# A change to a kernel

A Trainium2 kernel in Tile. Each change is traced through the code before it is run; then its result is given, and at the end why.

## The inputs

From the reference program:

~~~python
D_MODEL = 1024
BATCH = 1
SEQ = 2048
DEPTH = 1
CTX_LEN = 256
GRID_W = 64
CHUNK = 128
ROWS_PER_CHUNK = CHUNK // GRID_W
GM_HEADS = 8
GM_HEAD_DIM = 128
GM_WIDTH = GM_HEADS * GM_HEAD_DIM
SSD_HEADS = 16
SSD_HEAD_DIM = 64
SSD_WIDTH = SSD_HEADS * SSD_HEAD_DIM
SSD_STATE = 128
SSD_GROUPS = 2
SSD_HPG = SSD_HEADS // SSD_GROUPS
SSD_CONV = 5
SSD_CHUNK = 128
CONV_CH = SSD_WIDTH + 2 * SSD_GROUPS * SSD_STATE
SSD_IN_WIDTH = SSD_WIDTH + CONV_CH + 2 * SSD_HEADS
MIX_WIDTH = GM_WIDTH + SSD_WIDTH
IN_WIDTH = 2 * GM_WIDTH + SSD_IN_WIDTH
FFN_HIDDEN = -(-8 * D_MODEL // (3 * 256)) * 256
N_MOD = 6
EPS = 1e-6
kernel_name = "hybrid_gmlp_ssd_dit_block"
_first_inputs = setup_inputs
_narrow_inputs = setup_inputs
~~~

The reference program's inputs, by name, type and shape:

~~~text
x: float32 [1, 2048, 1024]
c: float32 [1, 1024]
ctx: float32 [1, 256, 1024]
c_ctx: float32 [1024]
w_ada: float32 [1, 1024, 6144]
b_ada: float32 [1, 6144]
norm1_w: float32 [1, 1024]
w_in: float32 [1, 1024, 4640]
gm_norm_w: float32 [1, 1024]
gm_ws: float32 [1, 8, 128, 128]
gm_bs: float32 [1, 8, 128]
conv_w: float32 [1, 5, 1536]
conv_b: float32 [1, 1536]
ssd_A_log: float32 [1, 2, 16]
ssd_dt_bias: float32 [1, 2, 16]
ssd_D: float32 [1, 16]
ssd_norm_w: float32 [1, 1024]
w_out: float32 [1, 2048, 1024]
norm2_w: float32 [1, 1024]
ffn_w13: float32 [1, 1024, 5632]
ffn_w2: float32 [1, 2816, 1024]
final_norm_w: float32 [1024]
~~~

## The kernel

This version passes the check below. Parts that the changes do not touch are left out, as marked.

~~~python
from contextlib import ExitStack
import concourse.bass as bass
import concourse.tile as tile
from concourse import bass_utils, mybir
from concourse._compat import with_exitstack
F32 = mybir.dt.float32
F32R = mybir.dt.float32r
I32 = mybir.dt.int32
AF = mybir.ActivationFunctionType
ALU = mybir.AluOpType
PSUM = bass.MemoryType.PSUM
P = 128
D = 1024
KT = D // P
SEQ = 2048
CTX = 256
NCH = SEQ // P
NCC = CTX // P
TB = 512
BLK = 1024
NH = 16
HD = 64
# ... lines 23 to 29 stand in the diff
NREC = 2
NX = 8
PRE = 3
NWP = 6
SIDE = 2.74
ADA0 = 4
NSK = 2
MOD1 = (1, 0, 1, 1, 0, 1, 1, 1)
XBC_ORDER = (8, 10, 9, 11, 0, 1, 2, 3, 4, 5, 6, 7)
HID = 2816
NJ = HID // P
EPS = 1e-6
GELU_C = 0.7978845608028654
GELU_A = 0.044715
U_XBC = 0
U_U = U_XBC + 12
U_V = U_U + 8
U_Z = U_V + 8
U_O = U_Z + 8
U_F = U_O + 16
N_UNITS = U_F + 3 * NJ
V_BADA = 0
V_N1 = 48
V_N2 = 56
V_FN = 64
V_SN = 72
V_GN = 80
V_CB = 88
V_CW = 100
V_N = V_CW + 60
C_LE = 0
C_GT = 128
C_GE = 256
C_LT = 384
C_ID = 512
C_N = 640
R_X = 0
R_B = 512
R_C = 640
R_WF = 768
R_WB = 896
R_N = 1024
@with_exitstack
def kernel_body(ctx: ExitStack, tc: tile.TileContext, xT, ctxp, cc, crow, wad1, wad2, vecs, rows,
                             gmb, wall, wdt, gmw, csts, outT, dbg=None):
    nc = tc.nc
# ... lines 76 to 89 stand in the diff
        return tpa.tile([P, 520], F32, name="tma", tag="tma")
    tmp = tma
    def xin():
        return xi.tile([P, 520], F32, name="xin", tag="xin")
    def sml():
        return sp.tile([P, 64], F32, name="sml", tag="sml")
    def mmp():
        return psm.tile([P, TB], F32, name="mmp", tag="mmp")
    def smp():
        return pss.tile([P, TB], F32, name="smp", tag="smp")
    def actt():
        return ap_.tile([P, 2, TB], F32R, name="actt", tag="actt")
    def bc(ap, n):
        return ap.broadcast_to(list(ap.shape[:-1]) + [n])
    rec = [[tc.dram_tile([4 if i < 4 else 2, P, R_N], F32, name=f"rec{i}{g}") for g in range(2)] for i in range(5)]
    fscr = [tc.dram_tile([1, 4 * 32 * P], F32, name=f"fscr{i}") for i in range(4)]
    hscr = [tc.dram_tile([P, D], F32, name=f"hscr{i}") for i in range(NCH)]
    zscr = [tc.dram_tile([P, D], F32, name=f"zscr{i}") for i in range(NCH)]
    mscr = [tc.dram_tile([P, SEQ], F32, name=f"mscr{i}") for i in range(8)]
    gmscr = [tc.dram_tile([P, SEQ], F32, name=f"gmscr{i}") for i in range(8)]
    sscr = [tc.dram_tile([D, TB], F32, name=f"sscr{i}") for i in range(4)]
    rscr = [tc.dram_tile([1, TB], F32, name=f"rscr{i}") for i in range(4)]
# ... lines 112 to 117 stand in the diff
    vec = keep.tile([P, V_N], F32, name="vec")
    ident = keep.tile([P, P], F32, name="ident")
    ones = keep.tile([P, P], F32, name="ones")
    V.memset(ones, 1.0)
    eps_t = keep.tile([P, 1], F32, name="eps_t")
    V.memset(eps_t, EPS)
    m_sb = keep.tile([P, 48, 2], F32, name="m_sb")
    a1 = keep.tile([P, KT, 2], F32, name="a1")
    a2 = keep.tile([P, KT], F32, name="a2")
    sc_t = keep.tile([P, KT, 2], F32, name="sc_t")
    S.activation(sc_t, cc_sb, AF.Tanh, scale=0.5)
    V.scalar_tensor_tensor(out=sc_t, in0=sc_t, scalar=1.0, in1=cc_sb, op0=ALU.add, op1=ALU.mult)
    def ada_load(n):
        for _ in range(n):
            w = actt().bitcast(F32).rearrange("p a b -> p (a b)")
            DMA.dma_start(w, wad1[len(ada_w)])
            ada_w.append(w)
    def ada_mm(nb, rs):
        pr = mmp()
        for k in range(KT):
            PE.matmul(pr[0:2, :], lhsT=sc_t[:, k, :], rhs=ada_w[nb * 4 + k // 2][:, (k % 2) * TB:(k % 2 + 1) * TB], start=(k == 0), stop=(k == KT - 1))
        r = tmp()
        V.tensor_scalar(out=r[0:2, :TB], in0=pr[0:2, :], scalar1=0.5, scalar2=None, op0=ALU.mult)
        rs.append(r)
    def ada_fin(rs):
        pt = smp()
        for i in range(16):
            PE.transpose(out=pt[:, 2 * i:2 * i + 2], in_=rs[i // 4][0:2, (i % 4) * P:(i % 4 + 1) * P], identity=ident[0:2, 0:2])
        V.tensor_tensor(out=m_sb[:, 0:16, :], in0=pt[:, :32].rearrange("p (a b) -> p a b", b=2),
                        in1=bc(vec[:, V_BADA:V_BADA + 16].rearrange("p (a o) -> p a o", o=1), 2), op=ALU.add)
    def ada_rest(mk):
        sb = []
        for i in range(2):
# ... lines 151 to 154 left out
            sb.append(r)
        mr = keep.tile([P, 32, 2], F32, name="mr")
        for i in range(32):
# ... lines 158 to 162 left out
            yield
        V.tensor_tensor(out=m_sb[:, 16:48, 0], in0=mr[:, :, 0], in1=mr[:, :, 1], op=ALU.add)
        V.tensor_tensor(out=m_sb[:, 16:48, 0], in0=m_sb[:, 16:48, 0], in1=vec[:, V_BADA + 16:V_BADA + 48], op=ALU.add)
        V.scalar_tensor_tensor(out=a2, in0=m_sb[:, 32:40, 0], scalar=1.0, in1=vec[:, V_N2:V_N2 + 8], op0=ALU.add, op1=ALU.mult)
# ... lines 167 to 173 left out
    def unit(u):
        assert order[upos[1]] == u
        upos[1] += 1
        while upos[0] < min(len(order), upos[1] + PRE):
            fifo.append(load_unit(order[upos[0]]))
            upos[0] += 1
        return fifo.pop(0)
    def load_unit(u):
        st = ws.tile([P, D], F32, name="ws", tag="ws")
        DMA.dma_start(st, wall[u])
        hi = wp.tile([P, D], F32R, name="whi", tag="whi")
        lo = wp.tile([P, D], F32R, name="wlo", tag="wlo")
        S.copy(hi, st)
        V.tensor_tensor(out=lo, in0=st, in1=hi.bitcast(F32), op=ALU.subtract)
        return hi, lo
    def mm3(ps, terms, late=False):
        n = len(terms)
        if late:
# ... lines 192 to 201 left out
    def newton(ms, w):
        y = sml()[:, :w]
        yi = y.bitcast(I32)
        a = sml()[:, :w]
        V.tensor_scalar(out=yi, in0=ms.bitcast(I32), scalar1=1, scalar2=None, op0=ALU.arith_shift_right)
        V.tensor_scalar(out=yi, in0=yi, scalar1=-1, scalar2=0x5F3759DF, op0=ALU.mult, op1=ALU.add)
        for _ in range(3):
# ... lines 209 to 212 left out
    def rstd_of(ps, n, mk):
        rb, t = mk(), mk()
        S.activation(rb[:, :n], ps[:, :n], AF.Ln, scale=1.0 / D, bias=eps_t)
        S.activation(rb[:, :n], rb[:, :n], AF.Exp, scale=-0.5)
        V.scalar_tensor_tensor(out=t[:, :n], in0=rb[:, :n], scalar=-0.5 / D, in1=rb[:, :n], op0=ALU.mult, op1=ALU.mult)
        V.scalar_tensor_tensor(out=t[:, :n], in0=ps[:, :n], scalar=EPS * D, in1=t[:, :n], op0=ALU.add, op1=ALU.mult)
        V.scalar_tensor_tensor(out=rb[:, :n], in0=t[:, :n], scalar=1.5, in1=rb[:, :n], op0=ALU.add, op1=ALU.mult)
        return rb
    def sq_acc(acc, x, mk, eng=V):
        sq = mk()
        S.activation(sq[:, :TB], x, AF.Square)
        if acc is None:
            return sq
        eng.tensor_tensor(out=acc[:, :TB], in0=acc[:, :TB], in1=sq[:, :TB], op=ALU.add)
        return acc
    def rstd_store(acc, dst, mk):
        ps = smp()
        PE.matmul(ps, lhsT=ones, rhs=acc[:, :TB], start=True, stop=True)
        rb = rstd_of(ps, TB, mk)
        DMA.dma_start(dst, rb[0:1, :TB])
    def stats_x(tb, mk):
        acc = None
        for k in range(KT):
            t = mk()
            DMA.dma_start(t[:, :TB], xT[k * P:(k + 1) * P, tb * TB:(tb + 1) * TB])
            acc = sq_acc(acc, t[:, :TB], mk)
            yield
        yield
        rstd_store(acc, rscr[tb], mk)
        yield
    def load_rb(src, mk):
        rb = mk()
        DMA.dma_start(rb[:, :TB], src.broadcast_to([P, TB]))
        return rb
    def modulate(xt, rb, dst, eng, a, sh):
        xt, rb = xt[:, :TB], rb[:, :TB]
        hi, lo = dst[:, 0, :], dst[:, 1, :]
        if eng is V:
            V.scalar_tensor_tensor(out=xt, in0=xt, scalar=a, in1=rb, op0=ALU.mult, op1=ALU.mult)
            S.activation(hi, xt, AF.Identity, bias=sh)
            V.scalar_tensor_tensor(out=lo, in0=xt, scalar=sh, in1=hi.bitcast(F32), op0=ALU.add, op1=ALU.subtract)
        else:
            G.tensor_tensor(out=xt, in0=xt, in1=rb, op=ALU.mult)
            S.activation(hi, xt, AF.Identity, scale=a, bias=sh)
            G.tensor_scalar(out=xt, in0=xt, scalar1=a, scalar2=sh, op0=ALU.mult, op1=ALU.add)
            V.tensor_tensor(out=lo, in0=xt, in1=hi.bitcast(F32), op=ALU.subtract)
    def load_h1(tb, rb):
        hs = []
        for k in range(KT):
            t = xin()
            DMA.dma_start(t[:, :TB], xT[k * P:(k + 1) * P, tb * TB:(tb + 1) * TB])
            h = actt()
            modulate(t, rb, h, (G, V)[MOD1[k]], a1[:, k, 0:1], m_sb[:, k, 0:1])
            hs.append(h)
        return hs
    def sum_sq(xs, n, eng=V):
        acc = None
        for x in xs:
            sq = tma()
            S.activation(sq[:, :n], x, AF.Square)
            if acc is not None:
                eng.tensor_tensor(out=acc[:, :n], in0=acc[:, :n], in1=sq[:, :n], op=ALU.add)
            else:
                acc = sq
        ps = smp()
        PE.matmul(ps[:, :n], lhsT=ones, rhs=acc[:, :n], start=True, stop=True)
        return rstd_of(ps, n, tma)
# ... lines 280 to 283 left out
    for k in range(KT):
        t = xin()
        DMA.dma_start(t[:, :TB], xT[k * P:(k + 1) * P, 2 * TB:3 * TB])
        x2s.append(t[:, :TB])
# ... lines 288 to 291 left out
    for i in range(KT // 2):
        t = wp.tile([P, D], F32R, name="wlo", tag="wlo").bitcast(F32)
        DMA.dma_start(t[:, :2 * NX2], ctxp[i])
        xcs.append(t[:, :2 * NX2])
    x3t = [wp.tile([P, D], F32R, name="whi", tag="whi").bitcast(F32) for _ in range(4)]
    x3s = [x3t[k // 2][:, (k % 2) * TB:(k % 2 + 1) * TB] for k in range(KT)]
    def first_units():
        fifo.append(load_unit(order[upos[0]]))
# ... lines 300 to 303 left out
    def scale(xs, rb, n, eng):
        for x in xs:
            eng.tensor_tensor(out=x, in0=x, in1=rb[:, :n], op=ALU.mult)
# ... lines 307 to 317 left out
    V.scalar_tensor_tensor(
        out=a1, in0=m_sb[:, 8:16, :], scalar=1.0,
        in1=bc(vec[:, V_N1:V_N1 + 8].rearrange("p (a o) -> p a o", o=1), 2), op0=ALU.add, op1=ALU.mult)
    cw = cst.tile([P, 12, 6], F32, name="cw")
    V.tensor_scalar(out=cw[:, :, 0:5], in0=vec[:, V_CW:V_CW + 60].rearrange("p (a b) -> p a b", b=5),
                    scalar1=0.5, scalar2=None, op0=ALU.mult)
    V.tensor_scalar(out=cw[:, :, 5], in0=vec[:, V_CB:V_CB + 12], scalar1=0.5, scalar2=None, op0=ALU.mult)
# ... lines 325 to 330 left out
    wd = tma()[:, :(KT + 1) * 32]
    G.memset(wd[:, KT * 32:], 0.0)
# ... lines 333 to 335 left out
    V.tensor_tensor(out=wd2[:, :, 1, :], in0=wd, in1=wd2[:, :, 0, :].bitcast(F32), op=ALU.subtract)
    sel = cst.tile([64, 32], F32, name="sel")
    V.tensor_tensor(out=sel, in0=ident[0:64, 0:32], in1=ident[0:64, 32:64], op=ALU.add)
    negA = cst.tile([P, 32], F32, name="negA")
    S.activation(negA, row[:, 32:64], AF.Exp)
    V.tensor_scalar(out=negA, in0=negA, scalar1=-1.0, scalar2=None, op0=ALU.mult)
# ... lines 342 to 349 left out
    def dt_block(c0, stat):
        nch = sum(n for n, _ in stat) // P
        dfs = []
        for n, xs in stat:
            pd = mmp()
            for k in range(KT):
                for h in range(2):
                    PE.matmul(pd[:, :n], lhsT=wd2f[:, k * 64:k * 64 + P], rhs=xs[k][h], start=(k == 0 and h == 0), stop=(k == KT - 1 and h == 1))
            df = tmp()
            S.copy(df[0:64, :n], pd[0:64, :n])
            dfs.append((df, n))
        yield
        ps = smp()
# ... lines 363 to 368 left out
        r = tma()
        e = tma()
        v3 = lambda t: t[:, :w].rearrange("p (a b) -> p a b", b=32)
        V.tensor_tensor(out=v3(r), in0=v3(ps), in1=row[:, 0:32].rearrange("p (o b) -> p o b", o=1).broadcast_to([P, nch, 32]), op=ALU.add)
        S.activation(e[:, :w], r[:, :w], AF.Abs)
        S.activation(e[:, :w], e[:, :w], AF.Exp, scale=-1.0)
        S.activation(e[:, :w], e[:, :w], AF.Ln, bias=1.0)
        dt = dt_sb[:, c0:c0 + nch, :]
        V.scalar_tensor_tensor(out=dt, in0=v3(r), scalar=0.0, in1=v3(e), op0=ALU.max, op1=ALU.add)
        a = r
        V.tensor_tensor(out=v3(a), in0=dt, in1=negA.rearrange("p (o b) -> p o b", o=1).broadcast_to([P, nch, 32]), op=ALU.mult)
# ... lines 380 to 387 left out
        V.tensor_scalar(out=nacs[:, cs, :], in0=acs[:, cs, 16:32], scalar1=-1.0, scalar2=None, op0=ALU.mult)
        for q in range(2):
# ... lines 390 to 392 left out
            t = tma()
# ... lines 394 to 397 left out
        V.tensor_tensor(out=ddt[:, cs, :], in0=ddt[:, cs, :], in1=dt, op=ALU.mult)
        S.activation(tot[:, cs, :], v3(pt), AF.Exp)
    def conv(raw, ch, n):
        acc = tma()
        S.activation(acc[:, :n], raw[:, 0:n], AF.Identity, scale=cw[:, ch, 0:1], bias=cw[:, ch, 5:6])
        for j in range(1, 5):
            V.scalar_tensor_tensor(out=acc[:, :n], in0=raw[:, j:j + n], scalar=cw[:, ch, j:j + 1], in1=acc[:, :n],
                                   op0=ALU.mult, op1=ALU.add)
        th = tma()
        S.activation(th[:, :n], acc[:, :n], AF.Tanh)
        V.scalar_tensor_tensor(out=acc[:, :n], in0=th[:, :n], scalar=1.0, in1=acc[:, :n], op0=ALU.add, op1=ALU.mult)
        return acc
    def to_tok(o, n, q, ch):
        g, coff = (ch // 4, R_X + (ch % 4) * P) if ch < 8 else (ch - 8, R_B)
        nt = n // P
        ps = smp()
        for c in range(nt):
            PE.transpose(out=ps[:, c * P:(c + 1) * P], in_=o[:, c * P:(c + 1) * P], identity=ident)
        t = tma()
# ... lines 417 to 419 left out
    def xbc(blk, hs, hc, tail):
        tb0 = blk * 2
        bt = {}
        def convs(ch, raws, rc):
            return (conv(rc, ch, 256) if rc is not None else None), [conv(raws[j], ch, TB) for j in range(2)]
        def finish(ch, oc, os):
            if oc is not None:
                to_tok(oc, 256, 4, ch)
                yield
            for j in range(2):
# ... lines 430 to 435 left out
                if ch >= 10:
# ... lines 437 to 443 left out
                    for roff, m in ((R_WF, C_LE), (R_WB, C_GE)):
                        t = tma()
# ... lines 446 to 449 left out
                yield
        def mm_ctx(ch, u, raws, rc):
# ... lines 452 to 455 left out
            S.copy(raws[0][:, 0:2], psc[:, 256:258])
            if ch < 10:
                S.copy(rc[:, 2:258], psc[:, 0:256])
                G.memset(rc[:, 0:2], 0.0)
                G.memset(rc[:, 258:260], 0.0)
        def mm_x(ch, u, raws, j, late=False):
            hi, lo = u
            ps = mmp()
            mm3(ps, [(hi[:, k * P:(k + 1) * P], lo[:, k * P:(k + 1) * P], hs[j][k][:, 0, :], hs[j][k][:, 1, :]) for k in range(KT)], late)
            S.copy(raws[j][:, 2:514], ps)
            if j == 0:
                G.tensor_copy(raws[1][:, 0:2], raws[0][:, 512:514])
                if blk == 1:
                    G.tensor_copy(halo[:, ch, :], raws[0][:, 2:4])
            else:
                G.tensor_copy(raws[0][:, 514:516], raws[1][:, 2:4])
                if blk == 1:
                    G.memset(raws[1][:, 514:516], 0.0)
                else:
                    G.tensor_copy(raws[1][:, 514:516], halo[:, ch, :])
        def bufs(ch):
            return [xin() for _ in range(2)], (tmp() if hc is not None and ch < 10 else None)
        pre = {}
        if hc is not None:
            for ch in XBC_ORDER[:NSK]:
                pre[ch] = (unit(U_XBC + ch),) + bufs(ch)
# ... lines 482 to 484 left out
        s1 = s2 = s3 = None
        for ch in XBC_ORDER:
            if s1 is not None:
                s3, s2 = s2, (s1[0],) + convs(*s1)
            if ch in pre:
                u, raws, rc = pre[ch]
                mm_x(ch, u, raws, 1, True)
                yield
            else:
                u = unit(U_XBC + ch)
                raws, rc = bufs(ch)
                if hc is not None:
                    mm_ctx(ch, u, raws, rc)
                else:
                    G.memset(raws[0][:, 0:2], 0.0)
                for j in range(2):
                    mm_x(ch, u, raws, j)
                    yield
                    if j == 0 and s3 is not None:
                        yield from finish(*s3)
                        s3 = None
            if s3 is not None:
                yield from finish(*s3)
                s3 = None
            s1 = (ch, raws, rc)
        next(tail)
        s1 = (s1[0],) + convs(*s1)
        yield from finish(*s2)
        next(tail, None)
        yield from finish(*s1)
# ... lines 515 to 517 left out
        V.scalar_tensor_tensor(out=s[:, :TB], in0=s[:, :TB], scalar=1.0, in1=ps, op0=ALU.add, op1=ALU.mult)
        S.activation(s[:, :TB], s[:, :TB], AF.Tanh, scale=GELU_C)
        V.scalar_tensor_tensor(out=s[:, :TB], in0=s[:, :TB], scalar=1.0, in1=ps, op0=ALU.add, op1=ALU.mult)
        return s
    def stat_terms(hs, c, us, off):
# ... lines 523 to 525 left out
        for k in range(KT):
            hi, lo = us[k // 2]
            fs = slice((k % 2) * TB, (k % 2 + 1) * TB)
            r.append((hs[j][k][:, 0, cs], hs[j][k][:, 1, cs], hi[:, fs], lo[:, fs]))
        return r
    def proj_u(blk, hs):
        for h0 in range(0, 8, 2):
            us = [unit(U_U + h0), unit(U_U + h0 + 1)]
            for j in range(2):
                ts_ = slice((blk * 2 + j) * TB, (blk * 2 + j + 1) * TB)
                for i, (hi, lo) in enumerate(us):
                    m = tmp()
                    DMA.dma_start(m[:, :TB], mscr[h0 + i][:, ts_])
                    ps = mmp()
                    mm3(ps, [(hi[:, k * P:(k + 1) * P], lo[:, k * P:(k + 1) * P], hs[j][k][:, 0, :], hs[j][k][:, 1, :]) for k in range(KT)])
                    t = gelu2(ps, tmp)
                    V.tensor_tensor(out=t[:, :TB], in0=t[:, :TB], in1=m[:, :TB], op=ALU.mult)
                    DMA.dma_start(gmscr[h0 + i][:, ts_], t[:, :TB])
                    yield
    def proj_v(blk, hs):
        def mixing(hh, j, vh):
            ts_ = slice((blk * 2 + j) * TB, (blk * 2 + j + 1) * TB)
            for h in range(4):
                hd = hh * 4 + h
                gw = sp.tile([P, 2, P], F32, name="gw", tag="gw", bufs=2)
# ... lines 551 to 555 left out
                m = tmp()
# ... lines 557 to 561 left out
        for hh in range(2):
            us = [unit(U_V + hh * 4 + i) for i in range(4)]
            for j in range(2):
                vh = []
                for c in range(4):
                    ps = mmp()
                    mm3(ps, stat_terms(hs, j * 4 + c, us, 0))
                    v = gelu2(ps, xin)
                    sq = tmp()
                    ms = sml()[:, :4]
# ... lines 572 to 577 left out
                    vh.append(v)
                    if c == 1 and prev is not None:
                        mixing(*prev)
                    yield
                prev = (hh, j, vh)
        mixing(*prev)
        yield
    def proj_z(blk, hs):
        for g in range(2):
            us = [unit(U_Z + g * 4 + i) for i in range(4)]
            for c in range(8):
                ps = mmp()
                mm3(ps, stat_terms(hs, c, us, 0))
                t = tmp()
                S.activation(t[:, :TB], ps, AF.Tanh, scale=0.5)
                V.scalar_tensor_tensor(out=t[:, :TB], in0=t[:, :TB], scalar=1.0, in1=ps, op0=ALU.add, op1=ALU.mult)
                DMA.dma_start(zscr[blk * 8 + c][:, g * TB:(g + 1) * TB], t[:, :TB])
                yield
    def state_in(rc, g, ci, d):
        xd = tma()
        o = d * 16 + g * 8
        V.tensor_tensor(out=xd[:, :TB].rearrange("p (a b) -> p a b", b=HD),
                        in0=rc[:, R_X:R_X + TB].rearrange("p (a b) -> p a b", b=HD),
                        in1=bc(ddt[:, ci, o:o + 8].rearrange("p (a o) -> p a o", o=1), HD), op=ALU.mult)
        ps = smp()
        PE.matmul(ps, lhsT=rc[:, R_B:R_B + P], rhs=xd[:, :TB], start=True, stop=True)
        return ps
    def state_step(pool, rc, g, ci, d, h):
        ps = state_in(rc, g, ci, d)
        if h is None:
# ... lines 608 to 611 left out
        t = tma()
        V.tensor_tensor(out=t[:, :TB].rearrange("p (a b) -> p a b", b=HD), in0=h.rearrange("p (a b) -> p a b", b=HD),
                        in1=bc(tot[:, ci, o:o + 8].rearrange("p (a o) -> p a o", o=1), HD), op=ALU.mult)
        V.tensor_tensor(out=h, in0=t[:, :TB], in1=ps, op=ALU.add)
# ... lines 616 to 622 left out
    def ssd_ctx(rp, hp):
        for g in range(2):
            c0, c1 = load_rec(rp, 16, g, False), load_rec(rp, 17, g, False)
            for d, order in ((0, ((16, c0), (17, c1))), (1, ((17, c1), (16, c0)))):
# ... lines 627 to 630 left out
                yield
    def ssd_bwd(rp, hp, chunks):
        for c in chunks:
            for g in range(2):
# ... lines 635 to 638 left out
                yield
# ... lines 640 to 643 left out
    def y_seg(st, c, g):
        rc = st["rc"]
        Gt = []
        for q in range(2):
            h0 = g * 8 + q * 4
            fb, bb = tma()[:, :TB], tma()[:, :TB]
# ... lines 650 to 652 left out
            A = tma()[:, :TB]
            for e in range(4):
                es = slice(e * P, (e + 1) * P)
                h = h0 + e
                S.activation(bb[:, es], bb[:, es], AF.Identity, bias=nacs[:, c, h:h + 1])
# ... lines 658 to 661 left out
            G.tensor_tensor(out=A, in0=A, in1=fb, op=ALU.mult)
            Gt.append(A)
            yield
        st["G"] = Gt
        if c < NCH - 1:
            xd = tma()[:, :TB]
            G.tensor_tensor(out=h3(xd), in0=h3(rc[:, R_X:R_X + TB]), in1=hv(ddt[:, c, g * 8:g * 8 + 8]), op=ALU.mult)
            st["xd"] = xd
        hb = tma()[:, :TB]
        DMA.dma_start(hb, hscr[c][:, g * TB:(g + 1) * TB])
        st["hb"] = hb
        yield
    def y_out(st, c, g, ms):
        rc, Gt, hb = st["rc"], st["G"], st["hb"]
        h = hst[(0, g)]
        py, pf, pb = smp(), smp(), smp()
# ... lines 678 to 682 left out
        ya, yb = tma()[:, :TB], hb
        V.tensor_tensor(out=h3(ya), in0=h3(pf), in1=hv(eac[:, c, g * 8:g * 8 + 8]), op=ALU.mult)
        V.tensor_tensor(out=h3(yb), in0=h3(pb), in1=hv(eac[:, c, 16 + g * 8:16 + g * 8 + 8]), op=ALU.mult)
        yield
        if c < NCH - 1:
            pS = smp()
            PE.matmul(pS, lhsT=rc[:, R_B:R_B + P], rhs=st["xd"], start=True, stop=True)
            G.tensor_tensor(out=h3(h), in0=h3(h), in1=hv(tot[:, c, g * 8:g * 8 + 8]), op=ALU.mult)
            V.tensor_tensor(out=h, in0=h, in1=pS, op=ALU.add)
        V.tensor_tensor(out=ya, in0=ya, in1=yb, op=ALU.add)
        V.tensor_tensor(out=ya, in0=ya, in1=py, op=ALU.add)
        G.tensor_tensor(out=h3(yb), in0=h3(rc[:, R_X:R_X + TB]), in1=hv(row[:, 64 + g * 8:64 + g * 8 + 8]), op=ALU.mult)
        V.tensor_tensor(out=ya, in0=ya, in1=yb, op=ALU.add)
        yield
        zt = tma()[:, :TB]
        DMA.dma_start(zt, zscr[c][:, g * TB:(g + 1) * TB])
        V.tensor_tensor(out=ya, in0=ya, in1=zt, op=ALU.mult)
        S.activation(zt, ya, AF.Square, accum_out=ms[:, g:g + 1])
        yield
        return ya
    def y_norm(ys, ms):
        V.tensor_scalar(out=ms, in0=ms, scalar1=1.0 / TB, scalar2=4 * EPS, op0=ALU.mult, op1=ALU.add)
# ... lines 705 to 707 left out
        yield
    def y_store(ys, c):
        for g in range(2):
# ... lines 711 to 713 left out
            t = tma()[:, :TB]
# ... lines 715 to 717 left out
            yield
    def ssd_y(rp):
        its = [(c, g) for c in range(NCH) for g in range(2)]
        st = {}
        st[0] = y_load(rp, *its[0])
        yield from y_seg(st[0], *its[0])
        st[1] = y_load(rp, *its[1])
        ys, ms, norm, store = [], None, None, None
        for i, (c, g) in enumerate(its):
            if i + 1 < len(its):
                yield from y_seg(st[i + 1], *its[i + 1])
            if norm is not None:
                yield from y_norm(*norm[:2])
                norm, store = None, (norm[0], norm[2])
            if g == 0:
                ys, ms = [], sml()[:, :2]
            y = yield from y_out(st.pop(i), c, g, ms)
            ys.append(y)
            if i + 2 < len(its):
                st[i + 2] = y_load(rp, *its[i + 2])
            if store is not None and g == 0:
                yield from y_store(*store)
                store = None
            if g == 1:
                norm = (ys, ms, c)
        yield from y_norm(*norm[:2])
        yield from y_store(norm[0], norm[2])
    def load_mix(tb, half):
        hj = []
        for k in range(KT):
            t = xin()
            if half == 0:
                DMA.dma_start(t[:, :TB], gmscr[k][:, tb * TB:(tb + 1) * TB])
                sn = 0.5
            else:
                DMA.dma_start(t[:, :TB], sscr[tb][k * P:(k + 1) * P, :])
                sn = vec[:, V_SN + k:V_SN + k + 1]
            a = actt()
            S.activation(a[:, 0, :], t[:, :TB], AF.Copy, scale=sn)
# ... lines 757 to 763 stand in the diff
            us = [unit(U_O + half * 8 + m0), unit(U_O + half * 8 + m0 + 1)]
            for j in range(2):
                ts_ = slice((blk * 2 + j) * TB, (blk * 2 + j + 1) * TB)
                for i, (hi, lo) in enumerate(us):
                    m = m0 + i
                    ps = mmp()
                    mm3(ps, [(hi[:, k * P:(k + 1) * P], lo[:, k * P:(k + 1) * P], hs[j][k][:, 0, :], hs[j][k][:, 1, :]) for k in range(KT)])
                    t = tmp()
                    DMA.dma_start(t[:, :TB], xT[m * P:(m + 1) * P, ts_] if half == 0 else x2scr[m][:, ts_])
                    V.scalar_tensor_tensor(out=t[:, :TB], in0=ps, scalar=m_sb[:, 16 + m, 0:1], in1=t[:, :TB], op0=ALU.mult, op1=ALU.add)
                    DMA.dma_start(x2scr[m][:, ts_], t[:, :TB])
                    if pend is not None:
# ... lines 776 to 786 stand in the diff
        for i in range(total):
            if i == total - lead:
                box.extend(fn())
            if next(gen, 0) is StopIteration:
                break
            yield
        yield from gen
    def run(*gens):
        live = [[g, r, 0.0] for g, r in gens]
        main = live[0]
        done = set()
        while len(done) < len(live):
            for i, l in enumerate(live):
                if i in done:
                    continue
                l[2] += l[1] if main[0] is not None else 1
                while l[2] >= 1:
                    l[2] -= 1
                    try:
                        next(l[0])
                    except StopIteration:
                        done.add(i)
                        break
    def chain(*gens):
        for g in gens:
            yield from g
    cctx = ExitStack()
    cp = cctx.enter_context(tc.tile_pool(name="ctxp", bufs=1))
    hcp = [cp.tile([P, 2, 2, NX2], F32R, name=f"hc{k}") for k in range(KT // 2)]
    hc = [hcp[k // 2][:, k % 2, :, :] for k in range(KT)]
    hs = [[], []]
    def put(x, dst, n, a, sh):
        S.activation(dst[:, 0, n], x, AF.Identity, scale=a, bias=sh)
        G.tensor_scalar(out=x, in0=x, scalar1=a, scalar2=sh, op0=ALU.mult, op1=ALU.add)
        V.tensor_tensor(out=dst[:, 1, n], in0=x, in1=dst[:, 0, n].bitcast(F32), op=ALU.subtract)
    for k in range(KT):
        h = actt()
        put(x2s[k], h, slice(0, TB), a1[:, k, 0:1], m_sb[:, k, 0:1])
        hs[0].append(h)
    for i, t in enumerate(xcs):
        ks = slice(2 * i, 2 * i + 2)
        t3 = t.rearrange("p (a b) -> p a b", a=2)
        for k in range(2):
            V.scalar_tensor_tensor(out=t3[:, k, 0:CTX], in0=t3[:, k, 0:CTX], scalar=a1[:, 2 * i + k, 1:2], in1=rbc[:, 0:CTX], op0=ALU.mult, op1=ALU.mult)
            V.tensor_scalar(out=t3[:, k, 0:CTX], in0=t3[:, k, 0:CTX], scalar1=m_sb[:, 2 * i + k, 1:2], scalar2=None, op0=ALU.add)
        V.tensor_tensor(out=t3[:, :, CTX:NX2], in0=t3[:, :, CTX:NX2],
                        in1=rbc[:, CTX:NX2].rearrange("p (o b) -> p o b", o=1).broadcast_to([P, 2, 2]), op=ALU.mult)
        V.tensor_tensor(out=t3[:, :, CTX:NX2], in0=t3[:, :, CTX:NX2], in1=bc(a1[:, ks, 0:1], 2), op=ALU.mult)
        V.tensor_tensor(out=t3[:, :, CTX:NX2], in0=t3[:, :, CTX:NX2], in1=bc(m_sb[:, ks, 0:1], 2), op=ALU.add)
        S.copy(hcp[i][:, :, 0, :], t3)
        V.tensor_tensor(out=hcp[i][:, :, 1, :], in0=t3, in1=hcp[i][:, :, 0, :].bitcast(F32), op=ALU.subtract)
    rb3 = sum_sq(x3s, TB, G)
    for k in range(KT):
        h = actt()
        V.tensor_tensor(out=x3s[k], in0=x3s[k], in1=rb3[:, :TB], op=ALU.mult)
        put(x3s[k], h, slice(0, TB), a1[:, k, 0:1], m_sb[:, k, 0:1])
        hs[1].append(h)
    def stat(hs_):
        return [(TB, [(h[:, 0, :], h[:, 1, :]) for h in hj]) for hj in hs_]
    for _ in xbc(1, hs, hc, dt_block(8, stat(hs) + [(CTX, [(h[:, 0, 0:CTX], h[:, 1, 0:CTX]) for h in hc])])):
        pass
    cctx.close()
    rp = mix.enter_context(tc.tile_pool(name="recp", bufs=NREC))
    hp = mix.enter_context(tc.tile_pool(name="hp", bufs=1))
    LEAD = 8
    h0 = []
    run((chain(proj_v(1, hs), proj_u(1, hs), early(proj_z(1, hs), 16, LEAD, lambda: [load_h1(j, load_rb(rscr[j], tmp)) for j in range(2)], h0)), 1),
        (chain(ssd_ctx(rp, hp), ssd_bwd(rp, hp, range(15, 7, -1)), stats_x(0, tma), stats_x(1, tma), ada_rest(tma)), 1.4))
    hs = h0
    for _ in xbc(0, hs, None, dt_block(0, stat(hs))):
        pass
    m1, m0, s0, s1, h2 = [], [], [], [], []
    run((chain(proj_z(0, hs), proj_v(0, hs), early(proj_u(0, hs), 16, 6, lambda: [load_mix(2, 0), load_mix(3, 0)], m1),
               early(out_half(1, 0, m1), 16, 4, lambda: [load_mix(0, 0), load_mix(1, 0)], m0),
# ... lines 861 to 876 stand in the diff
        return hlw.tile([P, D], F32R, name="hl4", tag="hl4")
    def split(x, hi, lo, eng=V):
        S.copy(hi, x)
        eng.tensor_tensor(out=lo, in0=x, in1=hi.bitcast(F32), op=ALU.subtract)
    def sub(o, a, b, eng):
        eng.tensor_tensor(out=o, in0=a, in1=b, op=ALU.subtract)
# ... lines 883 to 947 stand in the diff
            ms_ = slice(k * P, (k + 1) * P)
            t = hl[p, k]
            PE.matmul(ps, lhsT=hi[:, ms_], rhs=t[:, 0, :], start=first and k == 0, stop=False, skip_group_check=not first)
            PE.matmul(ps, lhsT=hi[:, ms_], rhs=t[:, 1, :], start=False, stop=False, skip_group_check=not first)
            PE.matmul(ps, lhsT=lo[:, ms_], rhs=t[:, 0, :], start=False, stop=k == 3, skip_group_check=not first)
    def w2_sums(i):
        a, b = w4(), w4()
        DMA.dma_start(a, wall[U_F + 3 * (2 * i) + 2])
        DMA.dma_start(b, wall[U_F + 3 * (2 * i + 1) + 2])
        s1, s2, s4 = t2(), t2(), t2()
        add(s1, a[:, A1], b[:, A1], G)
        sub(s2, s1, a[:, A0], G)
        sub(s4, b[:, A0], s2, G)
# ... lines 961 to 969 stand in the diff
            s = st[t] = {"A": mmp(), "B": smp()}
            f1_mm(s["A"], ws_[t], hl, 1, True)
            s["s1"] = t2()
            S.copy(s["s1"], s["A"])
            f1_mm(s["B"], ws_[t], hl, 2, True)
            add(s["s1"], s["B"], s["s1"], V)
        def stage_y(t):
            s = st[t]
            s["C"] = smp()
            f1_mm(s["A"], ws_[t], hl, 6, False)
            s["u2"] = t2()
            S.copy(s["u2"], s["A"])
            f1_mm(s["C"], ws_[t], hl, 5, True)
            s["c22"] = t2()
            S.copy(s["c22"], s["C"])
            f1_mm(s["A"], ws_[t], hl, 7, False)
            add(s["c22"], s["A"], s["c22"], V)
            S.activation(s["c22"], s["c22"], AF.Silu)
        def stage_z(t):
            s = st.pop(t)
            f1_mm(s["C"], ws_[t], hl, 3, False)
            add(s["u2"], s["C"], s["u2"], V)
            V.tensor_tensor(out=s["u2"], in0=s["u2"], in1=s["c22"], op=ALU.mult)
            f1_mm(s["A"], ws_.pop(t), hl, 4, False)
            S.activation(s["c22"], s["A"], AF.Silu)
            V.tensor_tensor(out=s["s1"], in0=s["s1"], in1=s["c22"], op=ALU.mult)
            act[t] = (s["s1"], s["u2"])
            if t % 2:
                (b11, b12), (b21, b22) = act.pop(t - 1), act.pop(t)
                t1, tt = t2(), t2()
                sub(t1, b12, b11, V)
                sub(tt, b22, t1, V)
                sub(b12, b22, b12, V)
                t4 = t2()
                sub(t4, b21, tt, V)
                for q, x in ((1, b11), (2, b21), (6, tt), (5, t1), (7, b12), (3, b22), (4, t4)):
                    DMA.dma_start(ascr[blk][t // 2][AQ[q]], x)
        for t in range(NJ + 1):
            if t + 2 < NJ:
                raws[t + 2] = f1_load(t + 2)
            if t + 1 < NJ:
                ws_[t + 1] = f1_prep(raws.pop(t + 1))
            if t < NJ:
                stage_x(t)
            if t > 0:
# ... lines 1015 to 1020 stand in the diff
        NK = NJ // 2
        steps = [(p, i) for p in STR_P for i in range(NK)]
        raw, rdy = {}, {}
        bank = {}
        x2 = {}
        def load(n):
            p, i = steps[n]
            w = raw[n] = w4()
            DMA.dma_start(w[:, A0], ascr[blk][i][AQ[p]])
            if p in WQ:
                src_ = wscr[i][WQ[p]]
            else:
                hh, c = {1: (2 * i, A0), 2: (2 * i + 1, A0), 4: (2 * i + 1, A1)}[p]
                src_ = wall[U_F + 3 * hh + 2][:, c]
            DMA.dma_start(w[:, A1], src_)
        def prep(n):
            w = raw.pop(n)
            hi, lo = hl4(), hl4()
            split(w, hi, lo)
            rdy[n] = (hi, lo)
        def upd(p, m):
            j, mo = {1: (0, 0), 2: (0, 0), 6: (1, 0), 3: (1, 0), 5: (1, 4), 7: (1, 4), 4: (0, 4)}[p]
            if (j, mo + m) not in x2:
                x = x2[j, mo + m] = t2()
                DMA.dma_start(x, x2scr[mo + m][:, (blk * 2 + j) * TB:(blk * 2 + j + 1) * TB])
            x = x2[j, mo + m]
            V.scalar_tensor_tensor(out=x, in0=bank[p][m], scalar=m_sb[:, 40 + mo + m, 0:1], in1=x, op0=ALU.mult, op1=ALU.add)
        acc = [None, None]
        LD, PP = 4, 2
        for n in range(LD):
            load(n)
        for n in range(PP):
            prep(n)
        for n, (p, i) in enumerate(steps):
            if n + LD < len(steps):
                load(n + LD)
            if n + PP < len(steps):
                prep(n + PP)
            if i == 0:
                bank[p] = bank[1] if p in (6, 7, 4) else bank[5] if p == 3 else [mmp() if p == 1 else smp() for _ in range(4)]
            hi, lo = rdy.pop(n)
            fst, lst, cont = i == 0 and p in (1, 2, 5), i == NK - 1, p not in (1, 2, 5)
            for m in range(4):
                ms_ = slice(TB + m * P, TB + (m + 1) * P)
                PE.matmul(bank[p][m], lhsT=hi[:, ms_], rhs=hi[:, A0], start=fst, stop=False, skip_group_check=cont)
                PE.matmul(bank[p][m], lhsT=hi[:, ms_], rhs=lo[:, A0], start=False, stop=False, skip_group_check=cont)
                PE.matmul(bank[p][m], lhsT=lo[:, ms_], rhs=hi[:, A0], start=False, stop=lst, skip_group_check=cont)
            if i == NK - 1:
                for m in range(4):
                    upd(p, m)
                    j, mm = {2: (0, m), 7: (1, 4 + m), 3: (1, m), 4: (0, 4 + m)}.get(p, (None, None))
                    if j is not None:
                        acc[j] = sq_acc(acc[j], x2[j, mm], t2, (G, V)[j] if p != 4 else V)
                if p == 3:
                    final(blk, 1, x2, acc[1])
                if p == 4:
                    final(blk, 0, x2, acc[0])
            next(side, None)
        for _ in side:
            pass
    def final(blk, j, x2, acc):
        ts_ = slice((blk * 2 + j) * TB, (blk * 2 + j + 1) * TB)
        ps = smp()
        PE.matmul(ps, lhsT=ones, rhs=acc[:, :TB], start=True, stop=True)
        rb = rstd_of(ps, TB, t2)
        for k in range(KT):
            x = x2[j, k]
            V.scalar_tensor_tensor(out=x, in0=x, scalar=vec[:, V_FN + k:V_FN + k + 1], in1=rb[:, :TB], op0=ALU.mult, op1=ALU.mult)
            DMA.dma_start(outT[k * P:(k + 1) * P, ts_], x)
    def slow(g, skip, every):
        for _ in range(skip):
            yield
# ... lines 1093 to 1105 stand in the diff
    g = {k: np.asarray(v) for k, v in inputs.items()}
    def col(a):
        return np.ascontiguousarray(a.reshape(-1, P).T)
    def stat_units(w):
        k, n = w.shape
        return w.reshape(KT, P, n // P, P).transpose(2, 1, 0, 3).reshape(n // P, P, KT * P)
    def move_units(w):
        return w.reshape(4, 2, P, 2, TB).transpose(3, 0, 2, 1, 4).reshape(8, P, 2 * TB)
    w_in = g["w_in"][0]
    wo = g["w_out"][0]
    w13 = g["ffn_w13"][0]
    w2 = g["ffn_w2"][0]
    f = np.empty((NJ, 3, P, D), w2.dtype)
    f[:, 0] = stat_units(w13[:, :HID])
    f[:, 1] = stat_units(w13[:, HID:])
    f[:, 2] = w2.reshape(NJ, P, D)
    wall = np.concatenate([
        stat_units(w_in[:, 3072:4608]), stat_units(w_in[:, 0:1024]), move_units(w_in[:, 1024:2048]),
        move_units(w_in[:, 2048:3072]), stat_units(wo[:D]), stat_units(wo[D:]), f.reshape(3 * NJ, P, D)])
    vecs = np.concatenate([
        col(g["b_ada"][0]), col(g["norm1_w"][0]), col(g["norm2_w"][0]), col(g["final_norm_w"]), col(g["ssd_norm_w"][0]),
        col(g["gm_norm_w"][0]), col(g["conv_b"][0]),
        g["conv_w"][0].reshape(5, 12, P).transpose(2, 1, 0).reshape(P, 60)], axis=1)
    rows = np.concatenate([g["ssd_dt_bias"][0].reshape(-1), g["ssd_A_log"][0].reshape(-1), g["ssd_D"][0]])[None]
    i = np.arange(P)
    cs = np.zeros((P, C_N), np.float32)
    cs[:, C_LE:C_LE + P] = i[:, None] <= i[None]
    cs[:, C_GT:C_GT + P] = i[:, None] > i[None]
# ... lines 1134 to 1136 left out
    out = {
        "xT": g["x"][0].T,
        "ctxp": np.concatenate([g["ctx"][0].T, g["x"][0].T[:, BLK - 2:BLK]], axis=1).reshape(4, 2, P, CTX + 2).transpose(0, 2, 1, 3).reshape(4, P, 2 * (CTX + 2)),
# ... lines 1140 to 1147 left out
def kernel(**inputs):
# ... lines 1149 to 1154 left out
    for name, a in lay.items():
        arrays[f"in_{name}_dram"] = a
        args.append(nc.dram_tensor(f"in_{name}_dram", a.shape, mybir.dt.from_np(a.dtype), kind="ExternalInput").ap())
    args.append(nc.dram_tensor("out_0_dram", (D, SEQ), F32, kind="ExternalOutput").ap())
# ... lines 1159 to 1162 left out
~~~

## The check

Each version is built for the chip and then run in the instruction-level simulator with its race detector on. The run must end, and the outputs must be finite and agree with the reference within bounds. A version can fail by a data race, a semaphore race, a deadlock, NaN or inf, wrong values, a read of memory that it has not written, or a refusal by the build. The simulator fills memory that was never written with NaN and refuses most reads of bytes that still belong to an earlier tile. Tile gives a tile its slot at its first write; tiles of one tag take their slots in the order in which the code first writes them, while other ready work may be reordered; a deadlock over slots is found when the kernel is built.

## Change 1, to the kernel above

~~~diff
--- before.py
+++ after.py
@@ -23,7 +23,8 @@
 STR_P = (1, 2, 6, 5, 7, 3, 4)
 AQ = {p: i for i, p in enumerate(STR_P)}
 WQ = {6: 0, 5: 1, 7: 2, 3: 3}
-NT2 = 18
+NT2A = 14
+NT2B = 3
 NW4 = 5
 NHL = 9
 NTMA = 14
@@ -76,14 +77,14 @@
     V, S, G, PE, DMA = nc.vector, nc.scalar, nc.gpsimd, nc.tensor, nc.sync
     keep = ctx.enter_context(tc.tile_pool(name="keep", bufs=1))
     pjs = ctx.enter_context(ExitStack())
-    wp = pjs.enter_context(tc.tile_pool(name="wp", bufs=NWP))
-    ws = pjs.enter_context(tc.tile_pool(name="ws", bufs=2))
-    ap_ = pjs.enter_context(tc.tile_pool(name="act", bufs=16))
-    xi = pjs.enter_context(tc.tile_pool(name="xin", bufs=NX))
-    sp = pjs.enter_context(tc.tile_pool(name="sml", bufs=8))
+    wp = pjs.enter_context(tc.tile_pool(name="wp", bufs=NWP, side="right"))
+    ws = pjs.enter_context(tc.tile_pool(name="ws", bufs=2, side="right"))
+    ap_ = pjs.enter_context(tc.tile_pool(name="act", bufs=16, side="right"))
     psm = ctx.enter_context(tc.tile_pool(name="psm", bufs=4, space=PSUM))
     pss = ctx.enter_context(tc.tile_pool(name="pss", bufs=4, space=PSUM))
     mix = ctx.enter_context(ExitStack())
+    xi = mix.enter_context(tc.tile_pool(name="xin", bufs=NX))
+    sp = mix.enter_context(tc.tile_pool(name="sml", bufs=8))
     cst = mix.enter_context(tc.tile_pool(name="cst", bufs=1))
     tpa = mix.enter_context(tc.tile_pool(name="tmpa", bufs=NTMA))
     def tma():
@@ -112,6 +113,7 @@
     r2scr = [tc.dram_tile([1, TB], F32, name=f"r2scr{i}") for i in range(4)]
     x2scr = [tc.dram_tile([P, SEQ], F32, name=f"x2scr{i}") for i in range(8)]
     ascr = [[tc.dram_tile([7, P, TB], F32, name=f"ascr{b}_{i}") for i in range(NJ // 2)] for b in range(2)]
+    cscr = {(p, k): tc.dram_tile([P, TB], F32, name=f"cscr{p}_{k}") for p in STR_P[2:] for k in range(4)}
     wscr = [tc.dram_tile([4, P, TB], F32, name=f"wscr{i}") for i in range(NJ // 2)]
     cc_sb = keep.tile([P, KT, 2], F32, name="cc_sb")
     DMA.dma_start(cc_sb, cc)
@@ -757,7 +759,7 @@
             V.scalar_tensor_tensor(out=a[:, 1, :], in0=t[:, :TB], scalar=sn, in1=a[:, 0, :].bitcast(F32), op0=ALU.mult, op1=ALU.subtract)
             hj.append(a)
         return hj
-    def out_half(blk, half, hs):
+    def out_half(blk, half, hs, tmp=tma, last=None, last_acc=None):
         acc = [None, None]
         pend = None
         for m0 in range(0, 8, 2):
@@ -776,11 +778,14 @@
                         rstd_store(*pend)
                         pend = None
                     if half == 1:
-                        acc[j] = sq_acc(acc[j], t[:, :TB], tmp)
+                        acc[j] = sq_acc(acc[j], t[:, :TB], last_acc if last_acc and j == 1 and m == 0 else tmp)
                         if m == 7:
                             pend = (acc[j], r2scr[blk * 2 + j], tmp)
                             if j == 1:
-                                rstd_store(*pend)
+                                if last is None:
+                                    rstd_store(*pend)
+                                else:
+                                    last.append(pend)
                                 pend = None
                     yield
     def early(gen, total, lead, fn, box):
@@ -861,16 +866,20 @@
                early(out_half(0, 0, m0), 16, 4, lambda: [load_mix(0, 1), load_mix(1, 1)], s0),
                early(out_half(0, 1, s0), 16, 2, lambda: [load_mix(2, 1), load_mix(3, 1)], s1)), 1),
         (chain(ssd_bwd(rp, hp, range(7, -1, -1)), ssd_y(rp)), SIDE))
-    for _ in out_half(1, 1, s1):
-        pass
     mix.close()
-    pjs.close()
-    hlp = ctx.enter_context(tc.tile_pool(name="hlp", bufs=1, reuse_waits="tile"))
-    t2p = ctx.enter_context(tc.tile_pool(name="t2p", bufs=NT2, reuse_waits="tile"))
+    t2a = ctx.enter_context(tc.tile_pool(name="t2a", bufs=NT2A, reuse_waits="tile"))
+    hla = ctx.enter_context(tc.tile_pool(name="hla", bufs=1, reuse_waits="tile"))
     w4p = ctx.enter_context(tc.tile_pool(name="w4p", bufs=NW4, reuse_waits="tile"))
-    hlw = ctx.enter_context(tc.tile_pool(name="hlw", bufs=NHL, reuse_waits="tile"))
+    t2n = [0]
+    late = []
+    accp = ctx.enter_context(tc.tile_pool(name="accp", bufs=1, reuse_waits="tile"))
+    def acc1():
+        return accp.tile([P, TB], F32, name="acc1", tag="acc1")
     def t2():
-        return t2p.tile([P, TB], F32, name="t2", tag="t2")
+        t2n[0] += 1
+        if late and t2n[0] % (NT2A + NT2B) >= NT2A:
+            return late[0].tile([P, TB], F32, name="t2", tag="t2")
+        return t2a.tile([P, TB], F32, name="t2", tag="t2")
     def w4():
         return w4p.tile([P, D], F32, name="w4", tag="w4")
     def hl4():
@@ -883,65 +892,97 @@
     def add(o, a, b, eng):
         eng.tensor_tensor(out=o, in0=a, in1=b, op=ALU.add)
     A0, A1 = slice(0, TB), slice(TB, D)
-    def prep_hl(blk):
-        hl = {(p, k): hlp.tile([P, 2, TB], F32R, name=f"hl{p}_{k}", tag=f"hl{p}_{k}") for p in STR_P for k in range(4)}
+    hl = {}
+    def hl_tiles(ps):
+        for p in ps:
+            pool = hla if p in STR_P[:2] else hlb
+            for k in range(4):
+                hl[p, k] = pool.tile([P, 2, TB], F32R, name=f"hl{p}_{k}", tag=f"hl{p}_{k}")
+    def prep_hl(blk, ps):
         rb = []
         for j in range(2):
             r = t2()
             DMA.dma_start(r, r2scr[blk * 2 + j].broadcast_to([P, TB]))
             rb.append(r)
-        def gen():
-            for k in range(4):
-                h = {}
-                for q in (0, 1):
-                    for j in range(2):
-                        kk = k + 4 * q
-                        x = t2()
-                        DMA.dma_start(x, x2scr[kk][:, (blk * 2 + j) * TB:(blk * 2 + j + 1) * TB])
-                        V.scalar_tensor_tensor(out=x, in0=x, scalar=a2[:, kk:kk + 1], in1=rb[j], op0=ALU.mult, op1=ALU.mult)
-                        S.activation(x, x, AF.Identity, bias=m_sb[:, 24 + kk, 0:1])
-                        h[q, j] = x
-                def put2(p, x, eng=V):
+        for k in range(4):
+            h = {}
+            for q in (0, 1):
+                for j in range(2):
+                    kk = k + 4 * q
+                    x = t2()
+                    DMA.dma_start(x, x2scr[kk][:, (blk * 2 + j) * TB:(blk * 2 + j + 1) * TB])
+                    V.scalar_tensor_tensor(out=x, in0=x, scalar=a2[:, kk:kk + 1], in1=rb[j], op0=ALU.mult, op1=ALU.mult)
+                    S.activation(x, x, AF.Identity, bias=m_sb[:, 24 + kk, 0:1])
+                    h[q, j] = x
+            def put2(p, x):
+                if p in ps:
                     t = hl[p, k]
-                    split(x, t[:, 0, :], t[:, 1, :], eng)
-                put2(1, h[0, 0])
-                put2(2, h[1, 0])
-                t1 = t2()
-                sub(t1, h[0, 1], h[0, 0], V)
-                tt = t2()
-                sub(tt, h[1, 1], t1, V)
-                put2(6, tt)
-                put2(5, t1)
-                sub(h[0, 1], h[1, 1], h[0, 1], G)
-                sub(tt, h[1, 0], tt, G)
-                put2(7, h[0, 1])
-                put2(3, h[1, 1])
-                put2(4, tt)
-                yield
-        return hl, gen()
+                    split(x, t[:, 0, :], t[:, 1, :])
+                else:
+                    DMA.dma_start(cscr[p, k], x)
+            yield 0
+            put2(1, h[0, 0])
+            put2(2, h[1, 0])
+            t1 = t2()
+            sub(t1, h[0, 1], h[0, 0], V)
+            tt = t2()
+            sub(tt, h[1, 1], t1, V)
+            put2(6, tt)
+            put2(5, t1)
+            yield 0
+            h12 = h[0, 1]
+            if 7 not in ps:
+                h12 = t2()
+            sub(h12, h[1, 1], h[0, 1], G)
+            t4 = tt if 7 in ps else t2()
+            sub(t4, h[1, 0], tt, G)
+            put2(7, h12)
+            put2(3, h[1, 1])
+            put2(4, t4)
+            yield 1
+    def hl_back(p):
+        xs = []
+        for k in range(4):
+            x = t2()
+            DMA.dma_start(x, cscr[p, k])
+            xs.append(x)
+        return xs
+    def hl_split(p, xs):
+        for k in range(4):
+            split(xs[k], hl[p, k][:, 0, :], hl[p, k][:, 1, :])
     def f1_load(jj):
         u, g = w4(), w4()
         DMA.dma_start(u, wall[U_F + 3 * jj + 1])
         DMA.dma_start(g, wall[U_F + 3 * jj])
         return u, g
-    def f1_prep(raw):
+    def f1_parts(raw, out):
         u, g = raw
         uh, ul = hl4(), hl4()
         split(u, uh, ul)
+        out.update({1: (uh[:, A0], ul[:, A0]), 2: (uh[:, A1], ul[:, A1])})
         sx = w4()
         add(sx[:, A1], g[:, A0], g[:, A1], G)
         sub(sx[:, A0], sx[:, A1], u[:, A0], G)
+        yield
         s4 = t2()
         sub(s4, u[:, A1], sx[:, A0], G)
         sub(g[:, A0], u[:, A0], g[:, A0], G)
         sh, sl = hl4(), hl4()
         split(sx, sh, sl)
+        out.update({6: (sh[:, A0], sl[:, A0]), 5: (sh[:, A1], sl[:, A1])})
+        yield
         gh, gl = hl4(), hl4()
         split(g, gh, gl)
+        out.update({7: (gh[:, A0], gl[:, A0]), 4: (gh[:, A1], gl[:, A1])})
+        yield
         s4t = hl4()
         split(s4, s4t[:, A0], s4t[:, A1])
-        return {1: (uh[:, A0], ul[:, A0]), 2: (uh[:, A1], ul[:, A1]), 6: (sh[:, A0], sl[:, A0]), 5: (sh[:, A1], sl[:, A1]),
-                7: (gh[:, A0], gl[:, A0]), 4: (gh[:, A1], gl[:, A1]), 3: (s4t[:, A0], s4t[:, A1])}
+        out[3] = (s4t[:, A0], s4t[:, A1])
+    def f1_prep(raw):
+        out = {}
+        for _ in f1_parts(raw, out):
+            pass
+        return out
     def f1_mm(ps, w, hl, p, first):
         hi, lo = w[p]
         for k in range(4):
@@ -961,9 +1002,8 @@
         sub(a[:, A1], a[:, A0], a[:, A1], G)
         for q, s in ((5, s1), (6, s2), (3, s4), (7, a[:, A1])):
             DMA.dma_start(wscr[i][WQ[q]], s)
-    def ffn1(blk, hl):
-        raws = {0: f1_load(0), 1: f1_load(1)}
-        ws_ = {0: f1_prep(raws.pop(0))}
+    def ffn1(blk, raws, first=None):
+        ws_ = {0: first or f1_prep(raws.pop(0))}
         st = {}
         act = {}
         def stage_x(t):
@@ -1015,6 +1055,8 @@
                 stage_z(t - 1)
             if t < NJ:
                 stage_y(t)
+            if blk == 0 and t == 0:
+                rstd_store(*box.pop())
             if blk == 0 and t % 2 == 1:
                 w2_sums(t // 2)
     def ffn2(blk, side):
@@ -1093,13 +1135,46 @@
         for _ in g:
             for _ in range(every):
                 yield
-    hl, g = prep_hl(0)
-    for _ in g:
-        pass
-    ffn1(0, hl)
-    hl, g = prep_hl(1)
-    ffn2(0, slow(g, 2, 10))
-    ffn1(1, hl)
+    box = []
+    raws = {}
+    back = {}
+    def border():
+        hl_tiles(STR_P[:2])
+        for i in prep_hl(0, STR_P[:2]):
+            yield
+        raws[0] = f1_load(0)
+        yield
+        raws[1] = f1_load(1)
+        back[6] = hl_back(6)
+    run((out_half(1, 1, s1, t2, box, acc1), 1), (border(), 1))
+    pjs.close()
+    hlw = ctx.enter_context(tc.tile_pool(name="hlw", bufs=NHL, reuse_waits="tile", side="right"))
+    hlb = ctx.enter_context(tc.tile_pool(name="hlb", bufs=1, reuse_waits="tile", side="right"))
+    late.append(ctx.enter_context(tc.tile_pool(name="t2b", bufs=NT2B, reuse_waits="tile", side="right")))
+    w0 = {}
+    parts = f1_parts(raws.pop(0), w0)
+    hl_tiles(STR_P[2:])
+    next(parts)
+    back[5] = hl_back(5)
+    next(parts)
+    hl_split(6, back[6])
+    back[7] = hl_back(7)
+    hl_split(5, back[5])
+    next(parts)
+    back[3] = hl_back(3)
+    hl_split(7, back[7])
+    next(parts, None)
+    back[4] = hl_back(4)
+    hl_split(3, back[3])
+    hl_split(4, back[4])
+    ffn1(0, raws, w0)
+    def prep_1():
+        hl_tiles(STR_P)
+        for i in prep_hl(1, STR_P):
+            if i:
+                yield
+    ffn2(0, slow(prep_1(), 2, 10))
+    ffn1(1, {0: f1_load(0), 1: f1_load(1)})
     ffn2(1, iter(()))
 def _layout(inputs):
     import numpy as np
~~~

### Trace

1. The diff, in order.
 - Constants: `NT2 = 18` becomes `NT2A = 14` and `NT2B = 3`.
 - Pools: `wp`, `ws` and `ap_` go to `side="right"`; `xi` and `sp` move into `mix`.
 - New DRAM tiles `cscr[p, k]`, for five products and four k.
 - `out_half` gains `tmp`, `last` and `last_acc`; the last `rstd_store` may be deferred.
 - New left pools `t2a`, `hla` and `accp`, beside the old `w4p`. `t2()` counts calls and sends residues 14, 15 and 16 modulo 17 to `late[0]`, once that exists.
 - `prep_hl` becomes a generator that spills to `cscr`; `hl_back` and `hl_split` restore.
 - `f1_prep` is cut into `f1_parts`; `ffn1` takes `raws` and `first`, and runs the deferred store at t = 0.
 - The tail runs `out_half(1, 1, ...)` beside `border()`, opens `hlw`, `hlb` and `t2b` on the right, then runs ffn1 and ffn2 twice.

2. Space while `pjs` is still open. Left: `t2a` 14·2048 = 28672, `hla` 8·4096 = 32768, `w4p` 20480, `accp` 2048, sum 83968. Right: `wp` 12·4096 = 49152, `ws` 8192, `ap_` 65536, sum 122880. The printed `keep` tiles: 640+512+512+32+384+64+32+64+256+64 = 2560. Total 209408, under about 208 KiB (the usable figure in the Trainium skill's SBUF page). Later, right is 36864+81920+6144 = 124928, total 211456. The old tail had 114688+36864+20480+36864 = 208896 plus `keep`, the same total. Fits.

3. Are closed pools still used? In `out_half(1, 1, ...)` the names are `unit` (`wp`, `ws`, open), `s1` (`ap_`, open), `mmp`, `smp`, `t2` and `acc1`. `sml` serves `newton` and the earlier stages, `xin` the loads already traced. `m_sb`, `a2`, `vec`, `ones` and `eps_t` are in `keep`. Nothing printed reaches into `mix`.

4. Is `cscr` written before it is read? `put2` stores 6 from `tt`, 5 from `t1`, 7 from `h12`, 3 from `h[1, 1]` and 4 from `t4`. With 7 not in `ps`, `h12` and `t4` are fresh tiles, so no stored value is overwritten by the algebra. `hl_back(6)` is traced after all four k, the rest later. These are Tile DRAM tiles, so write-then-read is tracked.

5. Deferred statistic: `box` holds `(acc[1], r2scr[3], t2)`, popped once in `ffn1(0)`. `prep_hl(1, ...)` reads `r2scr[3]` in `ffn2(0)`, after it. The accumulator has its own slot in `accp`. In order.

6. Do the split t2 pools hold the long-lived tiles? The old pool had 18 interchangeable slots. Now three slots belong to fixed residues, so the calls must be counted.
 - `out_half(1,1)`: 16 `t`, 15 squares (one goes to `acc1`), 2 for the j = 0 store: 33.
 - `prep_hl(0)`: 2 + 4·(4+2+2) = 34. `hl_back(6)`: 4. Count 71, all in `t2a`, since `late` is empty.
 - After `late.append`: backs of 5, 7, 3 and 4 are 16 calls, `s4` is 1. Count 88. Back 5 has residues 4..7, `s4` 8, back 7 9..12, back 3 13..16, back 4 0..3. The three tiles in `t2b` (from back 3) end in `hl_split(3, ...)`. Fine.

7. `ffn1(0)`: `s4` in 21 preps, 3 tiles in each of 22 stages = 66, `w2_sums` 11·3 = 33, odd `stage_z` 11·3 = 33, deferred store 2. Sum 155, count 243. The longest life is s1(0): to its last DMA there follow u2 and c22, rb and t, iteration 1's s4, s1, u2 and c22, three `w2_sums`, then s4, s1, t1, tt and t4: 16 calls, less than 17. One tile per residue at most is live, so neither pool overflows.

8. `ffn2(0, slow(prep_1(), 2, 10))`. 243 = 14·17 + 5, so the next call has residue 6. There are 77 steps.
 - n = 0 and 1: `slow` skips. n = 2: first group of `prep_hl(1)`: `rb` 6, 7; four x 8..11; `t1` 12; `tt` 13. All `t2a`.
 - n = 10, end of p = 1: `upd` makes `x2[0, 0..3]`, calls 252..255, residues 14, 15, 16, 0. So `x2[0,0]`, `x2[0,1]` and `x2[0,2]` take all three slots of `t2b`.
 - n = 12: second group, 1..6. n = 21, end of p = 2: `sq_acc` four times, 7..10, `acc[0]` being 7.
 - n = 22: third group, calls 266..271: x at 11, 12, 13 and 14; `t1` 15; `tt` 16. The fourth x needs a slot of `t2b`.

9. When do the three slots come free? `x2[0, m]` is read in `final(blk, 0, x2, acc[0])`, called only under `if p == 4` at n = 76; its last access is the DMA to `outT`. So call 269 waits for `final(0)`.

10. Could `final(0)` run ahead, given that ready work may be reordered? Continue the residues. p = 6 (n = 32): `x2[1, 0..3]` 0..3, then the fourth group 4..9. p = 5 (n = 43): `x2[1, 4..7]` 10..13. p = 7 (n = 54): squares 14, 15, 16, 0. p = 3 (n = 65): squares 1..4, then rb and t 5, 6. p = 4 (n = 76): `x2[0, 4..7]` 7..10, squares 11, 12, 13, 14. The last square, residue 14, is in `t2b` and is added into `acc[0]`, which the `ones` matmul of `final(0)` reads. Tiles of one tag get their slots in code order, so this square stands behind call 269, which waits for `final(0)`. The circle closes: `final(0)` → last square → call 269 → `x2[0, 0..2]` released by `final(0)`.

11. Does it hang on a side path or a miscount? `prep_1` yields only on the truthy value, once per k, matching n = 2, 12, 22, 32. Demand also exceeds what is free without that square: `acc[1]`, residue 14 at p = 7, is queued in `t2b` too. No timing frees a slot, since the uses of `x2[0, 0..2]` all lead to `final(0)`.

12. Weighing: space, operands, the spill route and ffn1 close. The mapping of calls to a three-slot pool gives all its slots to tiles that last to the end of `ffn2(0)`, while later tiles of that pool are needed to get there. This is independent of schedule and is met while slots are assigned, before any value exists. The forecast is a deadlock over t2 slots, found at the build.

Verdict before the run: it deadlocks (chance of passing: 4 in 100).

### Result

The version deadlocked.

~~~text
DeadlockException: Deadlock detected!
Tile t2_18270 (needed by I-18271, InstDMACopy from kernel.py::913) is waiting for a slot of tag 't2' (without tag= or offset=, a tile's tag is its name) of pool 't2b' (bufs=3); all of that tag's slots are held by t2_17963, t2_17966, t2_17969.
Tile t2_18516 (needed by I-18517, InstTensorTensor from kernel.py::891) is waiting for a slot of tag 't2' (without tag= or offset=, a tile's tag is its name) of pool 't2a' (bufs=14); all of that tag's slots are held by t2_17773, t2_17972, t2_18225, t2_18258, t2_18262, t2_18266, t2_18484, t2_18487, t2_18490, t2_18493, t2_18496, t2_18500, t2_18504, t2_18508.
Tile hl4_19023 (needed by I-19025, InstTensorTensor from kernel.py::889) is waiting for a slot of tag 'hl4' (without tag= or offset=, a tile's tag is its name) of pool 'hlw' (bufs=9); all of that tag's slots are held by hl4_18931, hl4_18932, hl4_18950, hl4_18951, hl4_18984, hl4_18985, hl4_19003, hl4_19004, hl4_19022.
Tile w4_19076 (needed by I-19077, InstDMACopy from kernel.py::1071) is waiting for a slot of tag 'w4' (without tag= or offset=, a tile's tag is its name) of pool 'w4p' (bufs=5); all of that tag's slots are held by w4_18981, w4_19000, w4_19019, w4_19038, w4_19057.
If the tiles on a line above must be live at the same time, raise bufs= for their tag or give some of them another tag.
  line 1234, in kernel: with tile.TileContext(nc) as tc:
~~~

## Trying a fix

Step 8 found it: t2_17963, t2_17966 and t2_17969, holding all of t2b (bufs=3), are x2[0, 0..2], and t2_18270 is the fourth x of prep_1's third group. The t2a line is group 4's t1; its fourteen holders include that stuck group's tiles. The repair must reserve t2b in ffn2.

~~~diff
--- before.py
+++ after.py
@@ -1061,4 +1061,5 @@
                 w2_sums(t // 2)
     def ffn2(blk, side):
+        t2b = late.pop()
         NK = NJ // 2
         steps = [(p, i) for p in STR_P for i in range(NK)]
@@ -1084,5 +1085,9 @@
             j, mo = {1: (0, 0), 2: (0, 0), 6: (1, 0), 3: (1, 0), 5: (1, 4), 7: (1, 4), 4: (0, 4)}[p]
             if (j, mo + m) not in x2:
-                x = x2[j, mo + m] = t2()
+                if (j, mo) == (0, 0) and m < 3:
+                    x = t2b.tile([P, TB], F32, name="t2", tag="t2")
+                else:
+                    x = t2()
+                x2[j, mo + m] = x
                 DMA.dma_start(x, x2scr[mo + m][:, (blk * 2 + j) * TB:(blk * 2 + j + 1) * TB])
             x = x2[j, mo + m]
@@ -1121,4 +1126,5 @@
         for _ in side:
             pass
+        late.append(t2b)
     def final(blk, j, x2, acc):
         ts_ = slice((blk * 2 + j) * TB, (blk * 2 + j + 1) * TB)
~~~

With late empty inside ffn2, only x2[0, 0..2] use t2b. The peak in t2a is the fourth group: x2[0, 3], acc[0], x2[1, 0..3], two rb, four x, t1 and tt, exactly 14. final(1) also reaches at most 14. ffn1 keeps its rotation and no byte is added. The margin is zero, and a race or value fault hidden by the build stop remains possible, yet the count favours a pass. Chance of passing: 84 in 100.

The patched version passed the check.

The pass confirms the pool routing; the patched version was not run on a chip. It cures the fault. `ffn2` gives up the rotation over both pools: its short-lived tiles share fourteen slots. The forecast's "exactly 14" and "The margin is zero" are false: both `rb` are last read before the fourth group's `t1` and `tt`, and `h[0, 0]` before `tt`, so that point holds 11 in program order. `final(1)` holds 12: `x2[0, 3]`, `acc[0]`, the eight `x2[1, ...]`, `rb` and `t`; `acc[1]` is last read by the matmul before them.

## Why change 1 failed

The deciding rule, from the message and Tile's slot order, is that a pool's slots serve only its own tiles, and a tile waits for a slot of the pool it was sent to, even when the last users of the tiles that hold those slots come later in the code and themselves depend on the waiting tile or on tiles queued behind it. `t2()` chose that pool by call count, without regard to how long the tile lives. The passing kernel was protected by its 18 interchangeable slots.

On a chip. The build stops while the instructions are being ordered, so no program exists and nothing reaches a chip.

The trace in hindsight. Steps 8 to 10 decided it: they place `x2[0, 0..2]` in all of `t2b` and name call 269 as the blocked tile, as the message does. Recounted: 71, 88 and 243 calls, residues 14 to 16 for calls 252 to 254, 14 for call 269. One detail of step 10 is false: at p = 4 `upd` and `sq_acc` alternate over m, so `x2[0, 4..7]` have residues 7, 9, 11 and 13 and the squares 8, 10, 12 and 14; the last square is still 14, so the argument stands. The trace did not see the second jam that follows from call 269: `t2a` is full at call 280, the fourth group's `t1`, because three x of the third group and `rb[1]` are still held there. The message settles the doubt of step 10: reordering frees nothing. Step 3 rests partly on left-out lines. The pass of the patched version bears out the trace's view that space, the spill route, the deferred statistic and `ffn1` hold.

To carry over. When one ring of slots is split into pools chosen by call count, run the count to the longest-lived tiles and see whether they take every slot of the small pool while a later call, needed before their release, maps to it.
